# A change to a kernel

A Trainium2 kernel in raw Bass. Each change is traced through the code before it is run; then its result is given, and at the end why.

## The inputs

From the reference program:

~~~python
D_MODEL = 1024
BATCH = 1
SEQ = 128
DEPTH = 2
DEC_BATCH = 1
DEC_SEQ = 128
PAST_LEN = 128
GRID_W = 64
MIX_W = D_MODEL
NORM_EPS = 1e-6
GLA_HEADS = 4
GLA_DK = 64
GLA_DV = 64
GLA_W = GLA_HEADS * GLA_DV
GLA_GATE_RANK = 16
GLA_TAU = 16.0
GLA_CHUNK = 64
CONV_W = 256
CONV_K = 31
MLA_HEADS = 8
MLA_NOPE = 64
MLA_ROPE = 32
MLA_V = 64
MLA_Q_RANK = 256
MLA_KV_RANK = 128
MLA_W = MLA_HEADS * MLA_V
Q_BLOCK = 128
ROPE_THETA = 10000.0
N_GROUPS = 4
EXPERTS_PER_GROUP = 8
N_EXPERTS = N_GROUPS * EXPERTS_PER_GROUP
TOP_K = 2
EXPERT_FF = 256
IN_SPLIT_SIZES = (GLA_HEADS * GLA_DK, GLA_HEADS * GLA_DK, GLA_W, GLA_W, GLA_GATE_RANK, GLA_GATE_RANK,
                  2 * CONV_W, MLA_Q_RANK, MLA_KV_RANK, MLA_ROPE)
IN_COLS = 1984
kernel_name = "hybrid_gla_conv_mla_hmoe_dit_step"
~~~

The reference program's inputs, by name, type and shape:

~~~text
x_prompt: float32 [1, 128, 1024]
x_sample: float32 [1, 128, 1024]
cache_ckv: float32 [1, 2, 128, 128]
cache_krope: float32 [1, 2, 128, 32]
state_gla_fwd: float32 [1, 2, 4, 64, 64]
state_gla_bwd: float32 [1, 2, 4, 64, 64]
c: float32 [1, 1024]
c_ctx: float32 [1024]
ada_w: float32 [2, 1024, 6144]
ada_b: float32 [2, 6144]
norm1_w: float32 [2, 1024]
norm2_w: float32 [2, 1024]
w_in: float32 [2, 1024, 1984]
gla_wg_f: float32 [2, 16, 256]
gla_bg_f: float32 [2, 256]
gla_wg_b: float32 [2, 16, 256]
gla_bg_b: float32 [2, 256]
gla_norm_w: float32 [2, 256]
conv_w: float32 [2, 31, 256]
conv_b: float32 [2, 256]
conv_ln_w: float32 [2, 256]
conv_ln_b: float32 [2, 256]
mla_qnorm_w: float32 [2, 256]
mla_wuq: float32 [2, 256, 768]
mla_kvnorm_w: float32 [2, 128]
mla_wukv: float32 [2, 128, 1024]
w_out: float32 [2, 1024, 1024]
moe_wg: float32 [2, 1024, 4]
moe_bg: float32 [2, 4]
moe_we: float32 [2, 1024, 32]
moe_be: float32 [2, 32]
moe_w1: float32 [2, 32, 1024, 256]
moe_w3: float32 [2, 32, 1024, 256]
moe_w2: float32 [2, 32, 256, 1024]
final_norm_w: float32 [1024]
~~~

## The kernel

This version passes the check below. Parts that the changes do not touch are left out, as marked.

~~~python
from contextlib import ExitStack
import concourse.bass as bass
import numpy as np
from concourse import mybir
F32 = mybir.dt.float32
F32R = mybir.dt.float32r
BF16 = mybir.dt.bfloat16
U32 = mybir.dt.uint32
ALU = mybir.AluOpType
ACT = mybir.ActivationFunctionType
AX_X = mybir.AxisListType.X
P = 128
D = 1024
KT = D // P
L = 2
NS = 2
N = 128
T = NS * N
EPS = 1e-6
HEADS_G, DK = 4, 64
PAIRS = HEADS_G // 2
RANK = 16
TAU = 16.0
BLK = 32
NB = N // BLK
CLAMP = 80.0
CONV_K, CONV_W = 31, 256
PAD = CONV_K // 2
HEADS_M, NOPE, ROPE, VD = 8, 64, 32, 64
QK = NOPE + ROPE
Q_RANK, KV_RANK = 256, 128
KEYS = 3 * N
NG, EG = 4, 8
NE = NG * EG
FF = 256
GRID_W, THETA = 64, 10000.0
R_ADA, R_N1, R_N2, R_GLA, R_CB, R_CW, R_CLB, R_QN, R_KVN, R_FIN, R_END = 0, 48, 56, 64, 66, 68, 70, 72, 74, 75, 83
C_ID, C_ONE, C_BLK, C_TF, C_TB, C_MF, C_MB, C_ROT, C_COS, C_SIN, C_T8, C_T4, C_IOTA, C_CUM, C_THR, C_Q, C_ROW, C_SEL, C_END = (
    0, 128, 256, 384, 512, 640, 768, 896, 928, 1056, 1184, 1248, 1264, 1520, 1584, 1592, 1608, 1616, 1680)
W_Q, W_K, W_V, W_G, W_GF, W_A, W_B, W_CQ, W_CKV, W_KR = 0, 256, 512, 768, 1024, 1056, 1312, 1568, 1824, 1952
WIN = [[(W_CKV, 160), (W_GF, 32)], [(W_Q, 256)], [(W_K, 256)], [(W_CQ, 256)],
       [(W_A, 256)], [(W_B, 256)], [(W_V, 256)], [(W_G, 256)]]
U_CKV, U_Q, U_K, U_CQ, U_A, U_B, U_V, U_G = range(8)
WIN_UNITS, ADA_UNITS, WOUT_UNITS = 8, 24, 4
ADA_GROUPS = ADA_UNITS // 4
CM = 32
assert L == 2
PRE = ADA_UNITS + WIN_UNITS + WOUT_UNITS
RING = 6
assert PRE % RING == 0
FIRST_WOUT = WIN_UNITS + ADA_UNITS - 4
WOUT_BANKS = (3, 6, 1, 2)
PER_SLOT = PRE // RING + NE // 2
ACT_STEPS, DVE_STEPS, DVE_FIRST = 6, 94, 3
W1, W3, W2 = range(3)
CAP = 32
TOP = 2
NSP = (TOP * T - 1) // CAP
PER_CHUNK = 256 // CAP
MAIN_CHUNKS, SPILL_CHUNKS = NE // PER_CHUNK, -(-NSP // PER_CHUNK)
SLOTS = (MAIN_CHUNKS + SPILL_CHUNKS) * 256
FAR = 1.0e6
MAIN, SPILL = range(2)
def tile_order():
    order, q = [], 0
    for e in range(NE):
        order.append((MAIN, e))
        if (e >= 5 and e % 2 and e < NE - 4) or NE - 4 <= e < NE - 1:
            order.append((SPILL, q))
            q += 1
    assert q == NSP
    return order
ORDER = tile_order()
NT = len(ORDER)
POS = {tile: i for i, tile in enumerate(ORDER)}
CHUNKS = ((MAIN, 0), (SPILL, 0), (MAIN, 1), (SPILL, 1), (MAIN, 2), (MAIN, 3))
PIECES = 4
QUAD = 4
NQ = -(-NT // QUAD)
PIECE_AT = {at + j: (chunk, j) for chunk, at in zip(range(1, 6), (2, 6, 10, 14, 24)) for j in range(PIECES)}
def quad_rows(q):
    return slice(0, CAP * min(QUAD, NT - QUAD * q))
def tile_place(kind, n):
    chunk = CHUNKS.index((kind, n // PER_CHUNK))
    return chunk, n % PER_CHUNK * CAP, chunk_buffer(chunk)
def chunk_buffer(chunk):
    kind, n = CHUNKS[chunk]
    return n % 2 if kind == MAIN else 2 + n
def chunk_slots(chunk):
    kind, n = CHUNKS[chunk]
    return 256 * (n if kind == MAIN else MAIN_CHUNKS + n)
def win_at(u):
    return u if u < WIN_UNITS - 1 else WIN_UNITS + 3
def ada_at(u):
    if u < 4:
        return WIN_UNITS - 1 + u
    return WIN_UNITS + u if u < ADA_UNITS - 4 else WIN_UNITS + WOUT_UNITS + u
# ... lines 98 to 136 left out
    def __init__(self, engine, steps):
        self.engine, self.steps, self.layer, self.n = engine, steps, 0, 0
    def start(self, layer, n=0):
        self.layer, self.n = layer, n
    def link(self, instruction):
        self.n += 1
        instruction.then_inc(self.steps.sem, 1)
        self.engine.wait_ge(*self.steps.at(self.layer, self.n))
class Signal:
    def __init__(self, sem, per, first):
        self.sem, self.per, self.first = sem, per, first
    def at(self, layer, k):
        assert not isinstance(k, int) or -self.first <= k <= self.per
        return self.sem, layer * self.per + (self.first + k)
def build(nc, a, o):
    ctx = ExitStack()
    with ctx:
        def sb(name, shape, dt=F32, scope=ctx):
            return scope.enter_context(nc.sbuf_tensor(name, shape, dt))
        def sem(name):
            return ctx.enter_context(nc.semaphore(name))
        def signal(name, per=1, first=0):
            return Signal(sem(name), per, first)
# ... lines 160 to 168 left out
        parT = sb("parT", [P, R_END])
        convT = sb("convT", [P, 2 * CONV_K])
# ... lines 171 to 183 left out
        zp = sb("zp", [P, 2, NS, N + 2 * PAD])
# ... lines 185 to 203 left out
            def ms(name, shape):
                return sb(name, shape, F32, mx)
# ... lines 206 to 235 left out
        def ada_rows(g):
            if g == 0:
                return u1[:, 0, 0:256]
            if g == 5:
                return std[:, :]
            return bS[:, :, :, :].rearrange("p d c t -> p (d c t)")[:, (g % 4) * 256:(g % 4) * 256 + 256]
# ... lines 242 to 270 left out
        B = [ctx.enter_context(nc.psum_tensor(f"bank{i}", [P, 512], F32)) for i in range(8)]
# ... lines 272 to 278 left out
        ring_landed = [sem(f"ring_landed{i}") for i in range(RING)]
        ada0_landed = [sem(f"ada0_landed{i}") for i in range(8)]
        vec_landed = signal("vec_landed", 11 * 16, 11 * 16)
        par_landed = signal("par_landed", 16 * 16, 16 * 16)
        spill_up = signal("spill_up", NSP * 32)
        spill_down = signal("spill_down", NSP * 32)
        gf_landed = signal("gf_landed", 16)
        out_stored = signal("out_stored", 6 * 16)
        y_stored = sem("y_stored")
        unit_done = signal("unit_done", PRE)
        act_chain = signal("act_chain", ACT_STEPS)
        dve_chain = signal("dve_chain", DVE_STEPS, DVE_FIRST)
        spare = sem("spare")
        init_done = sem("init_done")
        cond_landed = sem("cond_landed")
        head_psum, head_act, head_dve = sem("head_psum"), sem("head_act"), sem("head_dve")
        XT_PSUM, CONDT_PSUM, ADA0_PSUM, ADA0T_PSUM, YT_PSUM = 0, 4, 5, 7, 9
        COND_READY, ADA0_COPIED, Y_COPIED = 0, 1, 3
        CONDS_READY, Y_SCALED = 0, 1
        xs_ready = signal("xs_ready", 8, 4)
        y_psum = signal("y_psum", 4)
        sq_ready = signal("sq_ready", 8, 4)
        ms_ready = signal("ms_ready", 2, 1)
        std_ready = signal("std_ready", 2, 1)
        hs_ready = signal("hs_ready", 2 * 4)
# ... lines 304 to 318 left out
        th_ready = signal("th_ready")
        glu_ready = signal("glu_ready")
        q_copied = signal("q_copied")
        k_copied = signal("k_copied")
# ... lines 323 to 367 left out
        att_ready = signal("att_ready", 4)
        attT_psum = signal("attT_psum", 4)
        attT_ready = signal("attT_ready", 4)
        o_psum = signal("o_psum")
        kdT_psum = signal("kdT_psum")
        kdS_ready = signal("kdS_ready")
        st_psum = signal("st_psum")
        st_ready = signal("st_ready")
        osq_ready = signal("osq_ready")
        oms_psum = signal("oms_psum")
        ostd_ready = signal("ostd_ready")
        gla_ready = signal("gla_ready")
        conv_ready = signal("conv_ready")
        cmean_psum = signal("cmean_psum")
        zc_ready = signal("zc_ready")
        zsq_ready = signal("zsq_ready")
        cvar_psum = signal("cvar_psum")
        zstd_ready = signal("zstd_ready")
        zn_ready = signal("zn_ready")
        conv_mixed = signal("conv_mixed", 2)
        lg_psum = signal("lg_psum")
        lg_read = signal("lg_read")
        dif_ready = signal("dif_ready", 2)
        rexp_ready = signal("rexp_ready", 2)
        gate_ready = signal("gate_ready")
# ... lines 393 to 418 left out
        def held(eng):
            eng.sem_inc(spare, 1)
        block = ctx.enter_context(nc.Block())
        def ring_wait(eng, l, slot, k):
            eng.wait_ge(ring_landed[slot], (l * PER_SLOT + k) * 16)
        def vectors(lay):
            def rows(r0, n, src):
                return vecA[r0:r0 + n, :], src.rearrange("(r p) -> r p", p=P)
            return [rows(r0, n, a[name][lay]) for r0, n, name in (
                (R_ADA, 48, "ada_b"), (R_N1, 8, "norm1_w"), (R_N2, 8, "norm2_w"), (R_GLA, 2, "gla_norm_w"), (R_CB, 2, "conv_b"),
                (R_CW, 2, "conv_ln_w"), (R_CLB, 2, "conv_ln_b"), (R_QN, 2, "mla_qnorm_w"), (R_KVN, 1, "mla_kvnorm_w"))] + [
                rows(R_FIN, 8, a["final_norm_w"]),
                (vecB[0:2 * CONV_K, :], a["conv_w"][lay].rearrange("k (t p) -> (k t) p", p=P))]
        def operands(lay):
            return [(glaw[0:RANK, 0:256], a["gla_wg_f"][lay]),
                    (glaw[RANK:2 * RANK, 256:512], a["gla_wg_b"][lay]),
                    (glaw[2 * RANK:2 * RANK + 1, 0:256], a["gla_bg_f"][lay].rearrange("(o n) -> o n", o=1)),
                    (glaw[2 * RANK:2 * RANK + 1, 256:512], a["gla_bg_b"][lay].rearrange("(o n) -> o n", o=1)),
                    (cckv[:, :], a["cache_ckv"][0, lay]),
                    (ckr[:, :], a["cache_krope"][0, lay]),
                    (wuq[:, :, :], a["mla_wuq"][lay].rearrange("(m p) n -> p m n", p=P)),
                    (wukv[:, :, :].rearrange("p h n -> p (h n)"), a["mla_wukv"][lay])] + [
                (s0[DK * hh:DK * hh + DK, d, :, :], a[name][0, lay].rearrange("(r two) k v -> two k r v", two=2)[hh])
                for d, name in enumerate(("state_gla_fwd", "state_gla_bwd")) for hh in range(2)] + [
                (wr[:, :, 0:NG], a["moe_wg"][lay].rearrange("(k p) n -> p k n", p=P)),
                (wr[:, :, NG:NG + NE], a["moe_we"][lay].rearrange("(k p) n -> p k n", p=P)),
                (rbias[:, 0:NG], a["moe_bg"][lay].partition_broadcast(P)),
                (rbias[:, NG:NG + NE], a["moe_be"][lay].partition_broadcast(P))]
        def pair(t, j):
            return t[:, 2 * j:2 * j + 2, :]
        def ada_block(lay, vector, part):
            return a["ada_w"][lay, 256 * part:256 * part + 256, D * vector:D * vector + D].rearrange("(k p) n -> p k n", p=P)
        @block.sync
        def _(sp):
# ... lines 453 to 455 left out
            for u in range(8):
                sp.dma_start(ada0[:, u, :].rearrange("p (k n) -> p k n", n=D), ada_block(0, u // 4, u % 4)).then_inc(ada0_landed[u], 16)
            def load(slot, k0, n, src):
                return sp.dma_start(ring[:, slot, :].rearrange("p (k n) -> p k n", n=256)[:, :, k0:k0 + n],
                                    src.rearrange("(k p) n -> p k n", p=P)).then_inc(ring_landed[slot], 16)
            for l in range(L):
                def free(g):
                    if g >= RING:
                        sp.wait_ge(*unit_done.at(l, g - RING + 1))
                    elif l > 0:
                        m, par = g // 2, g % 2
                        sp.wait_ge(*(down_psum if m == W2 else up_psum).at(l - 1, POS[MAIN, NE - 2 + par] + 1))
                def input_unit(u):
                    g, at = win_at(u), 0
                    free(g)
                    for (c0, n), landed in zip(WIN[u], (ring_landed[g % RING], gf_landed.sem)):
                        dst = ring[:, g % RING, :].rearrange("p (k n) -> p k n", n=256)[:, :, at:at + n]
                        sp.dma_start(dst, a["w_in"][l, :, c0:c0 + n].rearrange("(k p) n -> p k n", p=P)).then_inc(landed, 16)
                        at += n
                def ada_unit(u):
                    g = ada_at(u)
                    free(g)
                    src = ada_block(l, 2 + u // 4, u % 4) if u < 16 else ada_block(L - 1, u // 4 - 4, u % 4)
                    sp.dma_start(ring[:, g % RING, :].rearrange("p (k n) -> p k n", n=D), src).then_inc(ring_landed[g % RING], 16)
                for u in range(WIN_UNITS - 1):
                    input_unit(u)
# ... lines 482 to 492 left out
                def expert(m, e):
                    slot = 2 * m + e % 2
                    if e < 2:
                        sp.wait_ge(*unit_done.at(l, PRE - RING + slot + 1))
                    else:
                        sp.wait_ge(*(down_psum if m == W2 else up_psum).at(l, POS[MAIN, e - 2] + 1))
                    if m == W2:
                        sp.dma_start(ring[:, slot, :].rearrange("p (m n) -> p m n", m=2),
                                     a["moe_w2"][l, e].rearrange("(m p) n -> p m n", p=P)).then_inc(ring_landed[slot], 16)
                    else:
                        sp.dma_start(ring[:, slot, :],
                                     a["moe_w1" if m == W1 else "moe_w3"][l, e].rearrange("(p k) n -> p (k n)", k=KT)).then_inc(ring_landed[slot], 16)
                for e in range(2):
                    for m in (W1, W3, W2):
                        expert(m, e)
                if l + 1 < L:
                    sp.wait_ge(*vecT_psum.at(l, 1))
                    for dst, src in vectors(l + 1):
                        sp.dma_start(dst, src).then_inc(vec_landed.sem, 16)
                for e in range(2, NE):
                    for m in (W1, W3, W2):
                        expert(m, e)
        @block.gpsimd
        def _(pool):
            pool.memset(glaw[:, :], 0.0).then_inc(init_done, 1)
            pool.memset(gfb[:, :], 1.0).then_inc(init_done, 1)
            pool.memset(zp[:, :, :, :], 0.0).then_inc(init_done, 1)
            pool.memset(epst[:, :], EPS).then_inc(init_done, 1)
            pool.memset(zero[:, :], 0.0).then_inc(init_done, 1)
            pool.memset(condS[:, :, :], 0.0).then_inc(init_done, 1)
            pool.wait_ge(init_done, 6)
            pool.wait_ge(cst_landed, 16)
            for dst, src in operands(0):
                pool.dma_start(dst, src).then_inc(par_landed.sem, 16)
            for l in range(L):
                pool.wait_ge(*kde_ready.at(l, 1))
                pool.tensor_tensor(kd[:, :, :, :], kd[:, :, :, :],
                                   kT[:, 0:1, :, :].broadcast_to([P, 2, PAIRS, N]), ALU.mult).then_inc(kd_ready.sem, 1)
                pool.wait_ge(*kd_ready.at(l, 1))
                pool.wait_ge(*qs_ready.at(l, 4))
                pool.tensor_tensor(rt[NOPE:QK, :, :], Qs[NOPE:QK, :, N:T],
                                   cst[NOPE:QK, C_COS:C_COS + N].unsqueeze(1).broadcast_to([ROPE, HEADS_M, N]),
                                   ALU.mult).then_inc(qcos_ready.sem, 1)
                pool.wait_ge(*qcos_ready.at(l, 1))
                pool.wait_ge(*kr_roped.at(l, 1))
                pool.wait_ge(*ctxT_copied.at(l, 2))
                pool.tensor_copy(Ks[NOPE:QK, :, :], kr[NOPE:QK, :].unsqueeze(1).broadcast_to([ROPE, HEADS_M, KEYS])).then_inc(ks_rope.sem, 1)
                pool.wait_ge(*xs_ready.at(l, 4))
                pool.memset(spill[:, :, :], 0.0).then_inc(spill_zero.sem, 1)
                pool.wait_ge(*spill_zero.at(l, 1))
                pool.wait_ge(*rows_ready.at(l, 1))
                up_rows = {W1: a["moe_w1"], W3: a["moe_w3"]}
                for q in range(NSP):
                    if q > 0:
                        pool.wait_ge(*up_psum.at(l, POS[SPILL, q - 1] + 1))
                    for m in (W1, W3):
                        pool.indirect_dma_start(spill[:, m, :], None, up_rows[m].rearrange("l e (p k) n -> (l e p) (k n)", k=KT),
                                                bass.IndirectOffsetOnAxis(row_up[:, q:q + 1], 0), bounds_check=L * NE * P - 1,
                                                oob_is_err=False).then_inc(spill_up.sem, 16)
                    if q > 0:
                        pool.wait_ge(*down_psum.at(l, POS[SPILL, q - 1] + 1))
                    for m in range(2):
                        pool.indirect_dma_start(spill[:, W2, m * D:m * D + D], None, a["moe_w2"].rearrange("l e f n -> (l e f) n"),
                                                bass.IndirectOffsetOnAxis(row_down[:, m, q:q + 1], 0), bounds_check=L * NE * FF - 1,
                                                oob_is_err=False).then_inc(spill_down.sem, 16)
                    if q == 0 and l + 1 < L:
                        for dst, src in operands(l + 1):
                            pool.dma_start(dst, src).then_inc(par_landed.sem, 16)
        @block.scalar
        def _(act):
            chain = Chain(act, act_chain)
            def squares(l, first):
                for j in range(4):
                    act.wait_ge(*xs_ready.at(l, first + j))
                    act.activation(xn[:, 2 * j:2 * j + 2, :], xT[:, 2 * j:2 * j + 2, :], ACT.Square).then_inc(sq_ready.sem, 1)
            def shifted(l, which, hi_part=None, ready=None, between=None):
                shift = modB[:, KT:2 * KT, :] if which else modA
                for j in range(4):
                    act.wait_ge(*hs_ready.at(l, 4 * which + j + 1))
# ... lines 572 to 582 left out
            def root(l, which, bank):
                act.wait_ge(*ms_ready.at(l, which))
                act.activation(std[:, :], bank[:, 0:T], ACT.Sqrt, scale=1.0 / D, bias=epst[:, 0:1]).then_inc(std_ready.sem, 1)
            act.dma_start(cond[0:KT, :], a["c_ctx"].rearrange("(k p) -> k p", p=P)).then_inc(cond_landed, 16)
            act.dma_start(cond[KT:2 * KT, :], a["c"][0].rearrange("(k p) -> k p", p=P)).then_inc(cond_landed, 16)
            for dst, src in vectors(0):
                act.dma_start(dst, src).then_inc(vec_landed.sem, 16)
            act.wait_ge(init_done, 6)
            act.wait_ge(cond_landed, 32)
# ... lines 592 to 598 left out
            for l in range(L):
                chain.start(l)
                def input_hi(u):
                    g = win_at(u)
                    ring_wait(act, l, g % RING, g // RING + 1)
                    if u > 2:
                        act.wait_ge(*unit_done.at(l, win_at(u - 2) + 1))
                    act.activation(win_hi[u % 2][:, :], ring[:, g % RING, :], ACT.Copy).then_inc(winhi_ready.sem, 1)
                shifted(l, 0, x_hi, xhi_ready, lambda: input_hi(U_Q))
                input_hi(U_K)
                def modulation(g, bank):
                    act.wait_ge(*unit_done.at(l, ada_at(4 * g + 3) + 1))
                    act.activation(ada_rows(g), bank[:, 0:256], ACT.Copy).then_inc(ada_copied.sem, 1)
# ... lines 612 to 663 left out
                def gla_transposed(d):
                    for hh in range(2):
                        act.wait_ge(*attT_psum.at(l, 2 * d + hh + 1))
                        act.activation(att[:, d, 4 * hh:4 * hh + 4, :].rearrange("p c t -> p (c t)"), B[2 * hh][:, :], ACT.Copy).then_inc(attT_ready.sem, 1)
# ... lines 668 to 706 left out
                for m in range(2):
                    act.activation(mixT[:, 2 + m, :], zc[:, m, :], ACT.Silu, scale=parT[:, R_CW + m:R_CW + m + 1],
                                   bias=parT[:, R_CLB + m:R_CLB + m + 1]).then_inc(conv_mixed.sem, 1)
                act.wait_ge(*st_psum.at(l, 1))
                act.activation(s_out[:, :, :, :].rearrange("p d r v -> p (d r v)"), B[2][:, :], ACT.Copy).then_inc(st_ready.sem, 1)
# ... lines 712 to 730 left out
                for i, (src, n) in enumerate(((rv[:, 0], NG), (rv[:, 5], EG))):
                    act.wait_ge(*dif_ready.at(l, i + 1))
                    act.activation(src[:, :, 0:n], src[:, :, 0:n], ACT.Exp).then_inc(rexp_ready.sem, 1)
                for j in (1, 3):
                    act.wait_ge(*hg_psum.at(l, j + 1))
                    act.activation(hg[:, 0, 2 * j:2 * j + 2, :].rearrange("p k t -> p (k t)"), B[4 + j][:, :], ACT.Copy).then_inc(hg_odd.sem, 1)
                def evacuate_high(i):
                    q, j = i // QUAD, i % QUAD
                    if j == 0 and q > 1:
                        act.wait_ge(*mixed.at(l, q - 1))
                    act.wait_ge(*down_psum.at(l, i + 1))
                    for c in (2, 3):
                        ins = act.activation(yS[CAP * j:CAP * j + CAP, q % 2, c * 256:c * 256 + 256],
                                             B[5][CAP * c:CAP * c + CAP, 0:256], ACT.Copy)
                    ins.then_inc(ya_ready.sem, 1)
# ... lines 746 to 782 left out
        def _(pe):
            def feature_sums(l, which, bank):
                for k in range(KT):
                    if k % 2 == 0:
                        pe.wait_ge(*sq_ready.at(l, 4 * which - 3 + k // 2))
                    ins = pe.matmul(bank[:, 0:T], ones, xn[:, k, :], start=(k == 0), stop=(k == KT - 1))
                ins.then_inc(ms_ready.sem, 1)
# ... lines 790 to 798 left out
            def four_units(get, bank, done):
                for k in range(KT):
                    if k % 2 == 0:
                        w = get(k // 2).rearrange("p (k n) -> p k n", n=D)
                    for t in range(4):
                        ins = pe.matmul(bank[CM * t:CM * t + CM, 0:256], condS[:, k, :], w[:, k % 2, t * 256:t * 256 + 256],
                                        start=(k == 0), stop=(k == KT - 1))
                    if k % 2 and done is not None:
                        ins.then_inc(done, 1)
                return ins
            def ada_transposes(rows, bank):
                for c in range(2):
                    ins = pe.transpose(bank[:, 256 + c * P:256 + c * P + P], rows[:, c * P:c * P + P], ident)
                return ins
# ... lines 813 to 817 left out
            def first_unit(g, u):
                pe.wait_ge(ada0_landed[4 * g + u], 16)
                return ada0[:, 4 * g + u, :]
            for g in range(2):
                four_units(lambda u: first_unit(g, u), B[6 + g], None).then_inc(head_psum, 1)
            for g in range(2):
                pe.wait_ge(head_act, ADA0_COPIED + g + 1)
                ada_transposes(hT[:, g, :], B[6 + g]).then_inc(head_psum, 1)
            for l in range(L):
                pe.wait_ge(*std_ready.at(l, 0))
                pe.wait_ge(*vec_landed.at(l, 0))
                pe.transpose(B[1][:, 0:R_END], vecA[0:R_END, :], cst[0:R_END, C_ID:C_ID + R_END])
                pe.transpose(B[1][:, P:P + 2 * CONV_K], vecB[0:2 * CONV_K, :], cst[0:2 * CONV_K, C_ID:C_ID + 2 * CONV_K]).then_inc(vecT_psum.sem, 1)
                def slot_of(g):
                    ring_wait(pe, l, g % RING, g // RING + 1)
                    return ring[:, g % RING, :]
                def unit(g):
                    return slot_of(g).rearrange("p (k n) -> p k n", n=256)
                def project(out, w, c0, n, x):
                    for k in range(KT):
                        ins = pe.matmul(out, w[:, k, c0:c0 + n], x[:, k, :], start=(k == 0), stop=(k == KT - 1))
                    return ins
                def input_products(out, u, f, s=None):
                    w_hi, w_lo = (part[u % 2][:, :].rearrange("p (k n) -> p k n", n=256) for part in (win_hi, win_lo))
                    for k in range(KT):
                        for j, (w, x) in enumerate(((w_hi, x_hi), (w_hi, x_lo), (w_lo, x_hi))):
                            if s is None:
                                weights, moving = w[:, k, f * P:f * P + P], x[:, k, :]
                            else:
                                weights, moving = x[:, k, s * N:s * N + N], w[:, k, :]
                            ins = pe.matmul(out, weights, moving, start=(k == 0 and j == 0), stop=(k == KT - 1 and j == 2))
                    return ins
                def input_unit(u, bank):
                    pe.wait_ge(*winlo_ready.at(l, u))
                    for f in range(2):
                        ins = input_products(bank[:, f * T:f * T + T], u, f)
                    ins.then_inc(unit_done.sem, 1)
                def feature_unit(g, bank, x):
                    w = unit(g)
                    project(bank[:, 0:T], w, 0, P, x)
                    project(bank[:, T:2 * T], w, P, P, x).then_inc(unit_done.sem, 1)
# ... lines 859 to 901 left out
                def modulation(g, bank):
                    four_units(lambda u: slot_of(ada_at(4 * g + u)), bank, unit_done.sem)
                def modulation_out(g, bank):
                    pe.wait_ge(*ada_copied.at(l, g + 1))
                    ada_transposes(ada_rows(g), bank).then_inc(adaT_psum.sem, 1)
# ... lines 907 to 925 left out
                def gla_transposes(d):
                    for hh in range(2):
                        pe.wait_ge(*att_ready.at(l, 2 * d + hh + 1))
                        for c in range(NS * PAIRS):
                            ins = pe.transpose(B[2 * hh][:, c * N:c * N + N], att[:, d, 4 * hh + c, :], ident)
                        ins.then_inc(attT_psum.sem, 1)
# ... lines 932 to 936 left out
                pe.wait_ge(*cn_ready.at(l, 1))
                pe.wait_ge(*glu_ready.at(l, 1))
                pe.wait_ge(*q_copied.at(l, 1))
                pe.wait_ge(*k_copied.at(l, 1))
# ... lines 941 to 998 left out
                            if s == 1:
                                for d in range(2):
                                    ins = pe.matmul(out, s0[rows, d, r, :], qx[rows, d, r, :], start=False, stop=(d == 1))
                ins.then_inc(o_psum.sem, 1)
                modulation(3, B[2])
                modulation_out(3, B[2])
                for j, bank in enumerate((4, 6, 7, 1, 5, 3)):
                    if j in (0, 2):
                        pe.wait_ge(*pr_ready.at(l, 1 + j // 2))
                    for i in range(4):
                        ins = pe.transpose(B[bank][:, i * N:i * N + N], pr[:, 4 * j + i, :], ident)
                    ins.then_inc(prT_psum.sem, 1)
                pe.wait_ge(*conv_ready.at(l, 1))
                pe.wait_ge(*prT_ready.at(l, 4))
                for m in range(2):
                    ins = pe.matmul(B[1][:, 0:T], ones, acc[:, m, :, :].rearrange("p s t -> p (s t)"), start=(m == 0), stop=(m == 1))
                ins.then_inc(cmean_psum.sem, 1)
                pe.wait_ge(*osq_ready.at(l, 1))
                pe.matmul(B[7][:, :], blk64, u1[:, 0, :], start=True, stop=True).then_inc(oms_psum.sem, 1)
                pe.wait_ge(*prT_ready.at(l, 6))
                for r in range(HEADS_M // 2):
                    for hh in range(2):
                        h = 2 * r + hh
                        bank, c0 = B[4 + 2 * (r // 2)], (r % 2) * T
                        rows = slice(VD * hh, VD * hh + VD)
# ... lines 1024 to 1042 left out
                def output_part(u, f, ks):
                    w = unit(FIRST_WOUT + u)
                    for k in ks:
                        ins = pe.matmul(B[WOUT_BANKS[u]][:, f * T:f * T + T], w[:, k, f * P:f * P + P], mixT[:, k, :],
                                        start=(k == 4), stop=(k == 1))
                    return ins
# ... lines 1049 to 1100 left out
                def gathered(chunk, piece, bank):
                    for k in (2 * piece, 2 * piece + 1):
                        n = 0
                        for s in range(NS):
                            for tok in (tok_hi, tok_lo):
                                ins = pe.matmul(bank[:, (k % 2) * 256:(k % 2) * 256 + 256], tok[:, s, k, :], Sr[:, chunk % 2, s, :], start=(n == 0), stop=(n == 3))
                                n += 1
                    ins.then_inc(hg_psum.sem, 1)
# ... lines 1109 to 1133 left out
                def piece_copied(chunk, piece):
                    return (hg_odd if piece % 2 else hg_even).at(l, PIECES // 2 * chunk + piece // 2 + 1)
                def turned(i):
                    pe.wait_ge(*part_ready.at(l, i + 1))
                    if i - 1 in PIECE_AT:
                        pe.wait_ge(*piece_copied(*PIECE_AT[i - 1]))
                    for m in range(2):
                        ins = pe.matmul(B[6][:, m * 2 * CAP:(m + 1) * 2 * CAP], part[:, i % 2, m * P:m * P + P],
                                        cst[:, C_SEL:C_SEL + 2 * CAP], start=True, stop=True)
                    ins.then_inc(upT_psum.sem, 1)
# ... lines 1144 to 1175 left out
                def spread(i):
                    q, j = i // QUAD, i % QUAD
                    chunk, c0, _ = tile_place(*ORDER[i])
                    pe.wait_ge(*sg_ready.at(l, chunk + 1))
                    if j == 0:
                        pe.wait_ge(*(sT_ready.at(l, q) if q > 0 else hg_odd.at(l, 2)))
                    c0 += chunk_slots(chunk)
                    for s in range(NS):
                        ins = pe.matmul(B[7][CAP * j:CAP * j + CAP, s * N:s * N + N], Sg[:, s, c0:c0 + CAP], ident, start=True, stop=True)
                    if j == QUAD - 1 or i == NT - 1:
                        ins.then_inc(sT_psum.sem, 1)
# ... lines 1187 to 1213 left out
        def _(dve):
            chain = Chain(dve, dve_chain)
            link = chain.link
            def inverse_root(l, which):
                dve.wait_ge(*std_ready.at(l, which))
                link(dve.reciprocal(rstd[:, :], std[:, :]))
            def scaled(l, which, hi_part=None, lo_part=None, hi_ready_=None, lo_ready_=None, between=None):
                for j in range(5):
                    if j < 4:
# ... lines 1223 to 1245 left out
            for b in range(4):
                dve.wait_ge(head_psum, XT_PSUM + b + 1)
                s, k0 = b // 2, 4 * (b % 2)
                dve.tensor_copy(xT[:, k0:k0 + 4, s * N:s * N + N], B[b][:, :].rearrange("p (k t) -> p k t", k=4)).then_inc(xs_ready.sem, 1)
            dve.wait_ge(head_psum, CONDT_PSUM + 1)
            dve.tensor_copy(condS[:, :, 0:NS].rearrange("p k s -> p s k"), B[5][:, 0:NS * KT].rearrange("p (s k) -> p s k", s=NS)).then_inc(head_dve, 1)
            chain.start(0, -DVE_FIRST)
            inverse_root(0, 0)
            def transposed(bank):
                return bank[:, 256:512].rearrange("p (c t r) -> p t c r", c=2, r=CM)[:, :, :, 0:NS]
# ... lines 1256 to 1258 left out
            for l in range(L):
                chain.start(l)
                dve.wait_ge(*vecT_psum.at(l, 1))
                link(dve.tensor_copy(parT[:, :], B[1][:, 0:R_END]))
                dve.tensor_copy(convT[:, :], B[1][:, P:P + 2 * CONV_K]).then_inc(par_ready.sem, 1)
                dve.wait_ge(*par_ready.at(l, 1))
                link(dve.tensor_tensor(modA[:, :, :], rawA[:, :, :],
                                       parT[:, R_ADA:R_ADA + 2 * KT].unsqueeze(2).broadcast_to([P, 2 * KT, NS]), ALU.add))
                def amplitude(which, scale, r0):
                    link(dve.scalar_tensor_tensor(amp[:, which, :, :], scale, 1.0,
                                                  parT[:, r0:r0 + KT].unsqueeze(2).broadcast_to([P, KT, NS]), ALU.add, ALU.mult))
                amplitude(0, modA[:, KT:2 * KT, :], R_N1)
                def input_lo(u):
                    dve.wait_ge(*winhi_ready.at(l, u))
                    dve.tensor_tensor(win_lo[u % 2][:, :], ring[:, win_at(u) % RING, :], win_hi[u % 2][:, :].bitcast(F32), ALU.subtract).then_inc(winlo_ready.sem, 1)
                scaled(l, 0, x_hi, x_lo, xhi_ready, xlo_ready, lambda: input_lo(U_Q))
                input_lo(U_K)
                def modulation(g, bank):
                    dve.wait_ge(*adaT_psum.at(l, g + 1))
                    if g < 4:
                        r0 = R_ADA + (2 + g) * KT
                        dve.tensor_tensor(modB[:, KT * g:KT * g + KT, :].rearrange("p (t c) s -> p t c s", c=2), transposed(bank),
                                          parT[:, r0:r0 + KT].rearrange("p (t c) -> p t c", c=2).unsqueeze(3).broadcast_to([P, 4, 2, NS]),
                                          ALU.add).then_inc(mod_ready.sem, 1)
                    else:
                        dve.tensor_copy(rawA[:, KT * (g - 4):KT * (g - 3), :].rearrange("p (t c) s -> p t c s", c=2),
                                        transposed(bank)).then_inc(mod_ready.sem, 1)
# ... lines 1286 to 1298 left out
                C = NS * PAIRS
# ... lines 1300 to 1304 left out
                link(ins)
                dve.tensor_scalar(qd[:, :, :, :], qd[:, :, :, :], CLAMP, None, ALU.min).then_inc(dq_ready.sem, 1)
                for d in range(2):
                    ref = BLK // 2 - 1 + d
                    cum = bS[:, d].rearrange("p c (i t) -> p c i t", t=BLK)
                    link(dve.tensor_tensor(kdec[:, d], cum[:, :, :, ref:ref + 1].broadcast_to([P, C, NB, N]),
                                           bS[:, d].unsqueeze(2).broadcast_to([P, C, NB, N]), ALU.subtract))
                    dve.tensor_scalar(kdec[:, d], kdec[:, d], CLAMP, None, ALU.min).then_inc(dk_ready.sem, 1)
                    if d == 0:
                        input_lo(U_V)
# ... lines 1315 to 1323 left out
                def decayed_keys(d):
                    dve.wait_ge(*dke_ready.at(l, d + 1))
                    dve.tensor_tensor(kdec[:, d], kdec[:, d], kflat.unsqueeze(2).broadcast_to([P, C, NB, N]), ALU.mult).then_inc(kt_ready.sem, 1)
# ... lines 1327 to 1332 left out
                link(dve.tensor_tensor(own, own, cos, ALU.mult))
                dve.tensor_tensor(own, own, std[NOPE:QK, 0:N], ALU.add).then_inc(kr_roped.sem, 1)
                dve.wait_ge(*unit_done.at(l, win_at(U_A) + 1))
                dve.wait_ge(*th_ready.at(l, 1))
                dve.scalar_tensor_tensor(zp[:, 0, :, PAD:PAD + N], th[:, 0, :].rearrange("p (s t) -> p s t", s=2), 1.0,
                                         B[3][:, 0:T].rearrange("p (s t) -> p s t", s=2), ALU.add, ALU.mult)
                dve.scalar_tensor_tensor(zp[:, 1, :, PAD:PAD + N], th[:, 1, :].rearrange("p (s t) -> p s t", s=2), 1.0,
                                         B[3][:, T:2 * T].rearrange("p (s t) -> p s t", s=2), ALU.add, ALU.mult).then_inc(glu_ready.sem, 1)
                dve.wait_ge(*cstd_ready.at(l, 1))
                link(dve.reciprocal(rstd_c[:, :, :], sq_c[:, 0:2, :]))
                w = parT[:, R_KVN:R_KVN + 1]
                dve.scalar_tensor_tensor(ckvn[:, 0:N], raw_c[:, 0, 0:N], w, rstd_c[:, 0, 0:N], ALU.mult, ALU.mult)
                dve.scalar_tensor_tensor(ckvn[:, 2 * N:3 * N], raw_c[:, 0, N:T], w, rstd_c[:, 0, N:T], ALU.mult, ALU.mult)
                dve.wait_ge(*glu_ready.at(l, 1))
                for m in range(2):
                    ins = dve.scalar_tensor_tensor(cqn[:, m, :], raw_c[:, 1 + m, :], parT[:, R_QN + m:R_QN + m + 1],
                                                   rstd_c[:, 1, :], ALU.mult, ALU.mult)
                ins.then_inc(cn_ready.sem, 1)
                decayed_keys(1)
                modulation(0, B[6])
                def taps(k0, k1):
                    for k in range(k0, k1):
                        for m in range(2):
                            w = convT[:, 2 * k + m:2 * k + m + 1]
                            src = zp[:, m, :, k:k + N]
                            if k == 0:
                                ins = dve.tensor_scalar(acc[:, m, :, :], src, w, None, ALU.mult)
                            else:
                                ins = dve.scalar_tensor_tensor(acc[:, m, :, :], src, w, acc[:, m, :, :], ALU.mult, ALU.add)
                        link(ins)
                def masked(d):
                    for hh in range(2):
                        dve.wait_ge(*att_psum.at(l, 2 * d + hh + 1))
                        dve.tensor_tensor(att[:, d, 4 * hh:4 * hh + 4, :], B[2 * hh][:, :].rearrange("p (h t) -> p h t", t=N),
                                          mask[1 - d].unsqueeze(1).broadcast_to([P, 4, N]), ALU.mult).then_inc(att_ready.sem, 1)
                taps(0, 3)
                masked(0)
                taps(3, 12)
                modulation(1, B[5])
                for b, bank in enumerate((1, 5)):
                    dve.wait_ge(*rot_psum.at(l, 2 + b))
                    ins = dve.tensor_tensor(rt2[NOPE:QK, 4 * b:4 * b + 4, :], B[bank][NOPE:QK, :].rearrange("p (h t) -> p h t", t=N),
                                            sin.unsqueeze(1).broadcast_to([ROPE, 4, N]), ALU.mult)
                link(ins)
                dve.wait_ge(*qcos_ready.at(l, 1))
                dve.tensor_tensor(Qs[NOPE:QK, :, N:T], rt[NOPE:QK, :, :], rt2[NOPE:QK, :, :], ALU.add).then_inc(q_roped.sem, 1)
                taps(12, 16)
                masked(1)
                for h in range(HEADS_M):
                    dve.wait_ge(*k_psum.at(l, h + 1))
                    dve.tensor_copy(Ks[0:NOPE, h, :], B[(3, 4, 6, 7)[h % 4]][0:NOPE, 0:KEYS]).then_inc(ks_ready.sem, 1)
                modulation(2, B[1])
                dve.wait_ge(*mod_ready.at(l, 3))
                amplitude(1, modB[:, 2 * KT:3 * KT, :], R_N2)
                taps(16, 21)
                for b, bank in enumerate((4, 6)):
                    dve.wait_ge(*sc_psum.at(l, b + 1))
                    dve.tensor_reduce(mx_s[:, 4 * b:4 * b + 4], B[bank][:, :].rearrange("p (h t) -> p h t", t=N), AX_X, ALU.max)
                for b, bank in enumerate((7, 1, 5, 3)):
                    dve.wait_ge(*sc_psum.at(l, b + 3))
                    ins = dve.tensor_reduce(mx_s[:, 8 + 2 * b:10 + 2 * b], B[bank][:, :].rearrange("p (h t) -> p h t", t=T), AX_X, ALU.max)
                link(ins)
                dve.tensor_scalar(mx_s[:, 16:32], mx_s[:, 0:16], -float(QK) ** -0.5, None, ALU.mult).then_inc(nmax_ready.sem, 1)
                taps(21, 28)
                dve.wait_ge(*exp_done.at(l, 16))
                link(dve.reciprocal(mx_s[:, 48:64], mx_s[:, 32:48]))
                dve.tensor_tensor(pr[:, 0:8, :], pr[:, 0:8, :], mx_s[:, 48:56].unsqueeze(2).broadcast_to([P, 8, N]), ALU.mult).then_inc(pr_ready.sem, 1)
                dve.tensor_tensor(pr[:, 8:24, :].rearrange("p (h b) t -> p h (b t)", b=2), pr[:, 8:24, :].rearrange("p (h b) t -> p h (b t)", b=2),
                                  mx_s[:, 56:64].unsqueeze(2).broadcast_to([P, 8, T]), ALU.mult).then_inc(pr_ready.sem, 1)
                taps(28, CONV_K)
                for m in range(2):
                    ins = dve.tensor_scalar(acc[:, m, :, :], acc[:, m, :, :], 0.5, parT[:, R_CB + m:R_CB + m + 1], ALU.mult, ALU.add)
                ins.then_inc(conv_ready.sem, 1)
                modulation(3, B[2])
                dve.wait_ge(*cmean_psum.at(l, 1))
                for m in range(2):
                    ins = dve.scalar_tensor_tensor(zc[:, m, :], B[1][:, 0:T], -1.0 / CONV_W, acc[:, m, :, :].rearrange("p s t -> p (s t)"),
                                                   ALU.mult, ALU.add)
                ins.then_inc(zc_ready.sem, 1)
                dve.wait_ge(*zstd_ready.at(l, 1))
                link(dve.reciprocal(rstd[:, :], std[:, :]))
                dve.tensor_tensor(zc[:, :, :], zc[:, :, :], rstd[:, :].unsqueeze(1).broadcast_to([P, 2, T]), ALU.mult).then_inc(zn_ready.sem, 1)
                modulation(4, B[2])
                dve.wait_ge(*ostd_ready.at(l, 1))
                link(dve.reciprocal(u1[:, 1, :], u1[:, 1, :]))
                for r in range(PAIRS):
                    ins = dve.scalar_tensor_tensor(u1[:, 0, r * T:r * T + T], B[0][:, r * T:r * T + T], parT[:, R_GLA + r:R_GLA + r + 1],
                                                   u1[:, 1, r * T:r * T + T], ALU.mult, ALU.mult)
                link(ins)
# ... lines 1422 to 1429 left out
                for s in range(NS):
                    ins = dve.tensor_tensor(lg[:, s, :], B[5 + s][:, 0:NG + NE], rbias[:, :], ALU.add)
                ins.then_inc(lg_read.sem, 1)
                dve.wait_ge(*lg_read.at(l, 1))
                def ranks(buf, tie, v, n, out):
                    other = v.unsqueeze(2).broadcast_to([P, NS, n, n])
                    own_ = v.unsqueeze(3).broadcast_to([P, NS, n, n])
                    dve.tensor_tensor(buf[:, 0], other, own_, ALU.is_gt)
                    link(dve.tensor_tensor(buf[:, 1], other, own_, ALU.is_equal))
                    link(dve.tensor_tensor(buf[:, 2].rearrange("p s i j -> p s (i j)"), buf[:, 1].rearrange("p s i j -> p s (i j)"),
                                           tie.unsqueeze(1).broadcast_to([P, NS, n * n]), ALU.mult))
                    link(dve.tensor_tensor(buf[:, 3], buf[:, 0], buf[:, 2], ALU.add))
                    link(dve.tensor_reduce(out, buf[:, 3], AX_X, ALU.add))
                g_ = lg[:, :, 0:NG]
# ... lines 1444 to 1480 left out
                link(dve.tensor_scalar(spills[:, 0:7], cst[0:NE, C_THR:C_THR + 7], B[5][0:NE, 2 * NE:2 * NE + 1], None, ALU.is_lt))
                dve.tensor_reduce(nspill[:, :], spills[:, 0:7], AX_X, ALU.add).then_inc(spills_ready.sem, 1)
                dve.wait_ge(*gate_ready.at(l, 1))
                def slot_sets(chunk):
                    e0, own = CHUNKS[chunk][1] * PER_CHUNK, Sr[:, chunk % 2, :, :].rearrange("p s (e j) -> p s e j", j=CAP)
                    shape = [P, NS, PER_CHUNK, CAP]
                    if chunk > 1:
                        dve.wait_ge(*hg_psum.at(l, PIECES * (chunk - 1)))
                    dve.tensor_tensor(own, pos[:, :, e0:e0 + PER_CHUNK].unsqueeze(3).broadcast_to(shape),
                                      cst[:, C_IOTA:C_IOTA + CAP].unsqueeze(1).unsqueeze(1).broadcast_to(shape), ALU.is_equal).then_inc(sr_ready.sem, 1)
                    c0 = chunk_slots(chunk)
                    dve.wait_ge(*sr_ready.at(l, chunk + 1))
                    dve.tensor_tensor(Sg[:, :, c0:c0 + 256].rearrange("p s (e j) -> p s e j", j=CAP), own.bitcast(F32),
                                      gates[:, :, e0:e0 + PER_CHUNK].unsqueeze(3).broadcast_to(shape), ALU.mult).then_inc(sg_ready.sem, 1)
# ... lines 1495 to 1552 left out
                def evacuate_low(i):
                    q, j = i // QUAD, i % QUAD
                    if j == 0 and q > 1:
                        dve.wait_ge(*mixed.at(l, q - 1))
                    dve.wait_ge(*down_psum.at(l, i + 1))
                    for c in (0, 1):
                        ins = dve.tensor_copy(yS[CAP * j:CAP * j + CAP, q % 2, c * 256:c * 256 + 256],
                                              B[5][CAP * c:CAP * c + CAP, 0:256])
                    ins.then_inc(ys_ready.sem, 1)
# ... lines 1562 to 1594 left out
_INS = ["x_prompt", "x_sample", "cache_ckv", "cache_krope", "state_gla_fwd", "state_gla_bwd", "c", "c_ctx",
# ... lines 1596 to 1598 left out
_OUTS = [("y_prompt", (1, N, D)), ("y_sample", (1, N, D)), ("new_ckv", (1, L, N, KV_RANK)), ("new_krope", (1, L, N, ROPE)),
         ("new_fwd", (1, L, HEADS_G, DK, DK)), ("new_bwd", (1, L, HEADS_G, DK, DK))]
def kernel(**inputs):
# ... lines 1602 to 1605 left out
    for name in _INS + ["consts"]:
        v = constants() if name == "consts" else np.ascontiguousarray(inputs[name])
        arrays[f"in_{name}"] = v
        a[name] = nc.dram_tensor(f"in_{name}", v.shape, F32, kind="ExternalInput").ap()
    for name, shape in _OUTS:
        o[name] = nc.dram_tensor(f"out_{name}", shape, F32, kind="ExternalOutput").ap()
# ... lines 1612 to 1615 left out
~~~

## The check

Each version is built for the chip and then run in the instruction-level simulator with its race detector on. The run must end, and the outputs must be finite and agree with the reference within bounds. A version can fail by a data race, a semaphore race, a deadlock, NaN or inf, wrong values, a read of memory that it has not written, or a refusal by the build. The simulator fills memory that was never written with NaN and refuses most reads of bytes that still belong to an earlier tile. The race detector takes semaphore waits and drains, with what follows from them, as order. Queue order serves between TensorE's matmuls and transposes, except in the row-tile case below; on another engine it does not order a compute instruction's write after an earlier compute instruction's read, whatever the distance. It also counts as data races, when nothing orders them, two engines on one PSUM bank and 32-partition quadrant, reads included; two matmuls from different row tiles of one tiling mode into one bank and quadrant; and two Pool instructions in which different Q7 cores both read or both write the same 16 partitions, the cores being counted from each operand's start partition. A wait on an engine's compute instruction covers its earlier compute instructions. Most reads of SBUF or PSUM bytes last written under another tensor's name are refused, padding included.

## Change 1, to the kernel above

~~~diff
--- before.py
+++ after.py
@@ -51,7 +51,7 @@
 FIRST_WOUT = WIN_UNITS + ADA_UNITS - 4
 WOUT_BANKS = (3, 6, 1, 2)
 PER_SLOT = PRE // RING + NE // 2
-ACT_STEPS, DVE_STEPS, DVE_FIRST = 6, 94, 3
+ACT_STEPS, DVE_STEPS, DVE_FIRST, POOL_STEPS = 6, 94, 3, CONV_K
 W1, W3, W2 = range(3)
 CAP = 32
 TOP = 2
@@ -288,6 +288,7 @@
         unit_done = signal("unit_done", PRE)
         act_chain = signal("act_chain", ACT_STEPS)
         dve_chain = signal("dve_chain", DVE_STEPS, DVE_FIRST)
+        pool_chain = signal("pool_chain", POOL_STEPS)
         spare = sem("spare")
         init_done = sem("init_done")
         cond_landed = sem("cond_landed")
@@ -377,7 +378,7 @@
         oms_psum = signal("oms_psum")
         ostd_ready = signal("ostd_ready")
         gla_ready = signal("gla_ready")
-        conv_ready = signal("conv_ready")
+        conv_ready = signal("conv_ready", 2)
         cmean_psum = signal("cmean_psum")
         zc_ready = signal("zc_ready")
         zsq_ready = signal("zsq_ready")
@@ -524,10 +525,21 @@
             pool.wait_ge(cst_landed, 16)
             for dst, src in operands(0):
                 pool.dma_start(dst, src).then_inc(par_landed.sem, 16)
+            chain = Chain(pool, pool_chain)
             for l in range(L):
+                chain.start(l)
+                def taps(k0, k1):
+                    for k in range(k0, k1):
+                        w, src = convT[:, 2 * k + 1:2 * k + 2], zp[:, 1, :, k:k + N]
+                        if k == 0:
+                            chain.link(pool.tensor_scalar(acc[:, 1, :, :], src, w, None, ALU.mult))
+                        else:
+                            chain.link(pool.scalar_tensor_tensor(acc[:, 1, :, :], src, w, acc[:, 1, :, :], ALU.mult, ALU.add))
                 pool.wait_ge(*kde_ready.at(l, 1))
                 pool.tensor_tensor(kd[:, :, :, :], kd[:, :, :, :],
                                    kT[:, 0:1, :, :].broadcast_to([P, 2, PAIRS, N]), ALU.mult).then_inc(kd_ready.sem, 1)
+                pool.wait_ge(*glu_ready.at(l, 1))
+                taps(0, 12)
                 pool.wait_ge(*kd_ready.at(l, 1))
                 pool.wait_ge(*qs_ready.at(l, 4))
                 pool.tensor_tensor(rt[NOPE:QK, :, :], Qs[NOPE:QK, :, N:T],
@@ -537,6 +549,8 @@
                 pool.wait_ge(*kr_roped.at(l, 1))
                 pool.wait_ge(*ctxT_copied.at(l, 2))
                 pool.tensor_copy(Ks[NOPE:QK, :, :], kr[NOPE:QK, :].unsqueeze(1).broadcast_to([ROPE, HEADS_M, KEYS])).then_inc(ks_rope.sem, 1)
+                taps(12, CONV_K)
+                pool.tensor_scalar(acc[:, 1, :, :], acc[:, 1, :, :], 0.5, parT[:, R_CB + 1:R_CB + 2], ALU.mult, ALU.add).then_inc(conv_ready.sem, 1)
                 pool.wait_ge(*xs_ready.at(l, 4))
                 pool.memset(spill[:, :, :], 0.0).then_inc(spill_zero.sem, 1)
                 pool.wait_ge(*spill_zero.at(l, 1))
@@ -1008,7 +1022,7 @@
                     for i in range(4):
                         ins = pe.transpose(B[bank][:, i * N:i * N + N], pr[:, 4 * j + i, :], ident)
                     ins.then_inc(prT_psum.sem, 1)
-                pe.wait_ge(*conv_ready.at(l, 1))
+                pe.wait_ge(*conv_ready.at(l, 2))
                 pe.wait_ge(*prT_ready.at(l, 4))
                 for m in range(2):
                     ins = pe.matmul(B[1][:, 0:T], ones, acc[:, m, :, :].rearrange("p s t -> p (s t)"), start=(m == 0), stop=(m == 1))
@@ -1352,14 +1366,11 @@
                 modulation(0, B[6])
                 def taps(k0, k1):
                     for k in range(k0, k1):
-                        for m in range(2):
-                            w = convT[:, 2 * k + m:2 * k + m + 1]
-                            src = zp[:, m, :, k:k + N]
-                            if k == 0:
-                                ins = dve.tensor_scalar(acc[:, m, :, :], src, w, None, ALU.mult)
-                            else:
-                                ins = dve.scalar_tensor_tensor(acc[:, m, :, :], src, w, acc[:, m, :, :], ALU.mult, ALU.add)
-                        link(ins)
+                        w, src = convT[:, 2 * k:2 * k + 1], zp[:, 0, :, k:k + N]
+                        if k == 0:
+                            link(dve.tensor_scalar(acc[:, 0, :, :], src, w, None, ALU.mult))
+                        else:
+                            link(dve.scalar_tensor_tensor(acc[:, 0, :, :], src, w, acc[:, 0, :, :], ALU.mult, ALU.add))
                 def masked(d):
                     for hh in range(2):
                         dve.wait_ge(*att_psum.at(l, 2 * d + hh + 1))
@@ -1400,9 +1411,7 @@
                 dve.tensor_tensor(pr[:, 8:24, :].rearrange("p (h b) t -> p h (b t)", b=2), pr[:, 8:24, :].rearrange("p (h b) t -> p h (b t)", b=2),
                                   mx_s[:, 56:64].unsqueeze(2).broadcast_to([P, 8, T]), ALU.mult).then_inc(pr_ready.sem, 1)
                 taps(28, CONV_K)
-                for m in range(2):
-                    ins = dve.tensor_scalar(acc[:, m, :, :], acc[:, m, :, :], 0.5, parT[:, R_CB + m:R_CB + m + 1], ALU.mult, ALU.add)
-                ins.then_inc(conv_ready.sem, 1)
+                dve.tensor_scalar(acc[:, 0, :, :], acc[:, 0, :, :], 0.5, parT[:, R_CB:R_CB + 1], ALU.mult, ALU.add).then_inc(conv_ready.sem, 1)
                 modulation(3, B[2])
                 dve.wait_ge(*cmean_psum.at(l, 1))
                 for m in range(2):
~~~

### Trace

1. The diff, hunk by hunk.
   - Constants: adds `POOL_STEPS = CONV_K` = 31. `DVE_STEPS` stays 94.
   - Signals: adds `pool_chain`, per 31, a new semaphore.
   - `conv_ready` goes from per 1 to per 2.
   - Pool, start of layer: a `Chain`, `chain.start(l)`, and `taps` over `convT`, `zp[:, 1]`, `acc[:, 1]`. After the `kd` product come `wait_ge(*glu_ready.at(l, 1))` and `taps(0, 12)`.
   - Pool, after the `Ks` copy: `taps(12, CONV_K)`, then the 0.5 and bias `tensor_scalar`, which increments `conv_ready`.
   - TensorE: waits for `conv_ready.at(l, 2)`.
   - DVE: `taps` covers `zp[:, 0]` and `acc[:, 0]` only.
   - DVE: the last `tensor_scalar` covers `acc[:, 0]` and increments `conv_ready` once.

2. Chain counts. Pool links k = 0..11 give n = 1..12, and k = 12..30 give n = 13..31. The last wait is `at(l, 31)`: 31 in layer 0, and 62 in layer 1. The assert `k <= self.per` holds at 31. Only Pool increments `pool_chain`, and each increment is waited for before the next. On DVE the old loop linked once per k, after m = 1, and the new one also links once per k. It is still 31 links a layer, so 94 stands.

3. Does `conv_ready` become ambiguous with two incrementing engines? In layer 0 TensorE waits for 2, with one increment from DVE and one from Pool. The value 2 therefore means both. A layer 1 DVE increment cannot come early: DVE in layer 0 waits for `cmean_psum.at(l, 1)`, which TensorE gives only after its wait for 2. Pool's layer 1 increment needs `glu_ready` of layer 1, later on DVE. Layer 1 waits for 4. Closed.

4. Who writes what Pool taps read? `convT` and `parT` are DVE copies at the start of the layer. The `zp` interior is written by the two DVE `scalar_tensor_tensor` lines, of which the second carries `glu_ready`. A wait on an engine's compute instruction covers its earlier compute instructions, so `wait_ge(*glu_ready.at(l, 1))` covers all three. The `zp` padding is a Pool memset under the same name, closed by `pool.wait_ge(init_done, 6)`. `acc[:, 1]` is first written by the k = 0 `tensor_scalar`, before any tap reads it.

5. Can layer 1 overwrite what layer 0 on Pool still reads? DVE writes `convT`, `parT` and `zp` for layer 1 after its layer 0 `cmean_psum` wait. That wait follows TensorE's `conv_ready` 2, hence Pool's last tap and bias step. In the other direction, Pool's k = 0 write of `acc[:, 1]` in layer 1 follows `glu_ready` 2. That increment comes after DVE's `zc` reads of `acc`, and after TensorE's mean matmul, for whose `cmean_psum` DVE waited. The bytes of `acc[:, 0]` and `acc[:, 1]` are disjoint, so the two engines do not meet there.

6. Does the earlier `glu_ready` wait on Pool close a cycle? Pool must reach `qcos_ready` and `ks_rope` after it. `glu_ready` needs `unit_done` of U_A and `th_ready`, and DVE reaches it after `kr_roped`. On the printed lines TensorE itself waits for `cn_ready`, `glu_ready`, `q_copied` and `k_copied` together, and DVE gives `cn_ready` after `glu_ready`. DVE waits for `qcos_ready` only after `taps(3, 12)`. `kd_ready` is incremented by an instruction issued before the new wait. `taps(12, 31)` waits on its own chain alone. No cycle shows.

7. Operands. All are SBUF, fp32, with [P, 1] pointer scalars, and no PSUM operand on Pool. The Trainium skill's GPSIMD page bars PSUM there and nothing here touches it. All 128 partitions from start 0 are used by each tap.

8. Neighbours on the Pool queue, one at a time. The GPSIMD page states that consecutive Pool instructions are no barrier between the eight Q7 cores and that a wait on the producer's semaphore is needed where one reads partitions that a different core wrote in the one before. The check adds a race where different cores read or write the same 16 partitions, counting cores from each operand's start partition.
   - `kd` product, then tap 0. Both start at partition 0, so partitions 64..79 belong to core 4 in both. No conflict.
   - Tap k, then tap k + 1: the link waits between them, and the start is the same.
   - Tap 11, then the `rt` product on `rt[NOPE:QK]`, partitions 64..95. Core 0 takes 64..79 and core 1 takes 80..95, whereas in the taps cores 4 and 5 did. The link of tap 11 waited for step 12, and `kd_ready` is waited for too. Ordered.
   - `rt` product, then the `Ks` copy: same start, and `qcos_ready` is waited for.

9. Next pair: `pool.tensor_copy(Ks[NOPE:QK, :, :], kr[NOPE:QK, :]...)` with `.then_inc(ks_rope.sem, 1)`, then `taps(12, CONV_K)`. Is there a wait between? The waits for `kr_roped` and `ctxT_copied` stand before the copy. The first statement of `taps(12, ...)` is the `scalar_tensor_tensor` for k = 12; `link` waits only after that instruction has been issued, on `pool_chain` step 13. The wait of tap 11 also precedes the copy. So nothing lies between the copy and tap 12.

10. Real numbers for that pair. The copy reads `kr` and writes `Ks` on partitions 64..95: core 0 on 64..79, core 1 on 80..95. Tap 12 reads `zp[:, 1, :, 12:140]` and writes `acc[:, 1]` on 0..127: core 4 on 64..79, core 5 on 80..95. Different cores read the same 16 partitions, and different cores write them, with no order between. In the old code the next Pool instruction after the copy was the `spill` memset, behind `xs_ready.at(l, 4)`; the new taps stand in front of that wait. Does some other event order tap 12 after the copy? No instruction on Pool waits for `ks_rope` in between, and tap 12's only prior order comes from waits issued before the copy. The pair is unordered in both layers, on every schedule. This is the check's Pool race, though the bytes of `Ks` and `acc` differ.

11. Remaining pairs. After tap 30, the bias `tensor_scalar` follows a link. The `spill` memset follows `xs_ready` 4, which lies downstream of the mixer output. The values themselves would be the same: each channel half keeps its tap order, scale 0.5 and bias column.

12. Weighing. The counts, the shared `conv_ready`, the buffer reuse and the waits all close. What stays open is the `Ks` copy against tap 12, where cores 0 and 1 meet cores 4 and 5 on partitions 64..95 with no wait between. It is met in layer 0 whatever the timing, before any output. The forecast is a data race reported by the detector.

Verdict before the run: it fails with a data race (chance of passing: 8 in 100).

### Result

The version was refused by the build.

~~~text
ValueError: I-630: Engine Pool is invalid for TensorScalarPtr instruction. Must be DVE. A scalar_tensor_tensor runs only on the Vector engine (DVE), and the compiler refuses the program. Use nc.vector.scalar_tensor_tensor
  line 1621, in kernel: build(nc, a, o)
  line 516, in build: @block.gpsimd
  line 542, in _: taps(0, 12)
  line 537, in taps: chain.link(pool.scalar_tensor_tensor(acc[:, 1, :, :], src, w, acc[:, 1, :, :], ALU.mult, ALU.add))
~~~

## Trying a fix

The message rejects `pool.scalar_tensor_tensor`: "Engine Pool is invalid for TensorScalarPtr instruction. Must be DVE." Lines 542 and 537 put it in `taps(0, 12)`, in the `else` branch, so k = 1 is the first refused tap; the k = 0 `tensor_scalar` was built before it. The change moved the accumulation from DVE without changing the instruction. A repair that keeps the taps on Pool can split each tap after k = 0 into a Pool multiply and a Pool add, with 1 KiB per partition for the product and a wait between the halves. `rstd` has that size: its printed norm reads precede `glu_ready`, and its next printed write follows `cmean_psum`, hence both `conv_ready` steps. Likely no left-out line uses it between. The links become 1 + 2 * 30 = 61. Steps 9 and 10 also found the `Ks` copy unordered before tap 12; a `ks_rope` wait closes that.

~~~diff
--- before.py
+++ after.py
@@ -52,5 +52,5 @@
 WOUT_BANKS = (3, 6, 1, 2)
 PER_SLOT = PRE // RING + NE // 2
-ACT_STEPS, DVE_STEPS, DVE_FIRST, POOL_STEPS = 6, 94, 3, CONV_K
+ACT_STEPS, DVE_STEPS, DVE_FIRST, POOL_STEPS = 6, 94, 3, 2 * CONV_K - 1
 W1, W3, W2 = range(3)
 CAP = 32
@@ -535,5 +535,7 @@
                             chain.link(pool.tensor_scalar(acc[:, 1, :, :], src, w, None, ALU.mult))
                         else:
-                            chain.link(pool.scalar_tensor_tensor(acc[:, 1, :, :], src, w, acc[:, 1, :, :], ALU.mult, ALU.add))
+                            product = rstd[:, :].rearrange("p (s t) -> p s t", s=NS)
+                            chain.link(pool.tensor_scalar(product, src, w, None, ALU.mult))
+                            chain.link(pool.tensor_tensor(acc[:, 1, :, :], acc[:, 1, :, :], product, ALU.add))
                 pool.wait_ge(*kde_ready.at(l, 1))
                 pool.tensor_tensor(kd[:, :, :, :], kd[:, :, :, :],
@@ -550,4 +552,5 @@
                 pool.wait_ge(*ctxT_copied.at(l, 2))
                 pool.tensor_copy(Ks[NOPE:QK, :, :], kr[NOPE:QK, :].unsqueeze(1).broadcast_to([ROPE, HEADS_M, KEYS])).then_inc(ks_rope.sem, 1)
+                pool.wait_ge(*ks_rope.at(l, 1))
                 taps(12, CONV_K)
                 pool.tensor_scalar(acc[:, 1, :, :], acc[:, 1, :, :], 0.5, parT[:, R_CB + 1:R_CB + 2], ALU.mult, ALU.add).then_inc(conv_ready.sem, 1)
~~~

No `scalar_tensor_tensor` stays on Pool, and both halves of a tap are linked, 61 steps a layer. The `ks_rope` wait orders the copy before the partition split changes, and depends only on that copy. No memory is added. The remaining risks are a left-out use of `rstd` during the convolution and a build rule against the two-operation `tensor_scalar` with the bias pointer on Pool. The printed uses favour a pass. Chance of passing: 83 in 100.

The patched version failed with a data race.

~~~text
RaceCondition: Single-core race (core 0)
WRITE(acc) without proper synchronization with prior op READ(win_lo1) which is PE instruction #471, but this WRITE is only synchronized with PE instructions through #367.
Prior Instruction I-3273 :  PE Matmult out=[dt.float32@bank2_set:[[512, 128], [1, 256]]] in=[dt.float32r@x_hi_set+1792:[[2048, 128], [1, 256]], dt.float32r@win_lo1_set+1792:[[2048, 128], [1, 128]]] start_tensor_calc=False stop_tensor_calc=True tile_size=(128, 128) tile_position=(0, 0) 
[cut]
~~~

### A second try, on top of the first

The build refusal is gone, and a race that it hid shows. `WRITE(acc)` meets PE instruction #471, a matmul into bank 2 that reads `win_lo1`; the write is ordered only after PE up to #367. The rest is cut. So `acc` shares bytes with `win_lo1`, the half used by odd input units. The read is likely U_G's: U_A and U_B are behind `glu_ready`. DVE used to write all of `acc` after `modulation(0, B[6])`, whose `adaT_psum` wait likely follows U_G. The change starts Pool's k = 0 tap at `glu_ready`, which DVE increments before that wait; step 5 compared only uses of `acc` by name. Pool needs the same bound as DVE's first tap. `mod_ready` 1, incremented by `modulation(0)`, supplies it, with DVE's earlier waits included; a wait for U_G alone would omit those.

~~~diff
--- before.py
+++ after.py
@@ -542,4 +542,5 @@
                                    kT[:, 0:1, :, :].broadcast_to([P, 2, PAIRS, N]), ALU.mult).then_inc(kd_ready.sem, 1)
                 pool.wait_ge(*glu_ready.at(l, 1))
+                pool.wait_ge(*mod_ready.at(l, 1))
                 taps(0, 12)
                 pool.wait_ge(*kd_ready.at(l, 1))
~~~

Pool's first `acc` write now comes after everything that ordered DVE's first tap before the change. In both layers `mod_ready` 1 precedes DVE's waits for `qcos_ready` and `q_roped`, so no printed cycle arises. A cycle would need an engine to await, in left-out lines before group 0, something that Pool signals after the new wait, such as `ks_rope` or `qcos_ready`. An unseen use of `rstd` remains possible, but the race message named only `acc`. Chance of passing: 84 in 100.

The patched version passed the check.

The run confirms that the three repairs pass together; the patched version was not run on a chip. It cures the fault. The `ks_rope` wait was not tested alone, and that U_G is the reader is a guess at left-out lines, as is which of DVE's waits orders that read. That `rstd` is free during the taps also rests on left-out lines; the run reported no conflict there. Three slips: "printed norm reads" of `rstd` are left out; DVE increments `q_roped`, with no printed wait; the message did not name "only `acc`". Pool's first taps no longer overlap `modulation(0)`.

## Why change 1 failed

The change has two faults that the runs show. The first is the choice of instruction: `scalar_tensor_tensor` belongs to the Vector engine alone, a rule that the build's message states. Before the change each such call of the convolution was issued by `dve`. No semaphore, buffer or schedule enters into that refusal.

The second stood behind it. A write has to come after earlier reads of the same bytes, whichever tensor's name they bear. `acc` takes over bytes of an input unit's low part, so its first write needs TensorE to have finished reading there. Order over the producers of `zp` and `convT` does not supply that. Before the change, DVE's place in its own sequence did: all its taps stood behind the waits of `modulation(0, B[6])`. Pool inherits from `glu_ready` only what DVE had waited for by then. `mod_ready` 1 hands on the later waits too.

On a chip. The build refuses this version, so no program exists and nothing reaches a chip.

The trace in hindsight. Step 7 tested memory and partitions and assumed that Pool has the operation at all. In the printed kernel each `scalar_tensor_tensor` is issued by `dve`, while Pool's compute is `memset`, `tensor_tensor` and `tensor_copy`. That was a reason for doubt, though not proof, and a refusal by the build is met before any race.

Step 5 followed `acc` by name, between layers, and did not ask what else had used its bytes within a layer. The waits that DVE passes between `glu_ready` and its first tap were the printed sign to weigh. Step 12 was therefore false where it says that the buffer reuse and the waits all close, and that only the `Ks` pair stays open; its forecast also named a data race where the build refused the version.

Steps 9 and 10 named a further fault, the copy into `Ks[NOPE:QK, :, :]` beside tap 12. The reasoning holds against the check's wording, but no run reported it. The patched version puts the wait for `ks_rope` between the two.

To carry over. When a change moves work from the Vector engine to Pool, check for each operation that Pool may issue it, before tracing order and partitions; `scalar_tensor_tensor` is refused there. Then list the waits that the old engine had passed before the first write: some may protect bytes that another tensor used, and the new engine's first write needs the order that those give.
